# A change to a kernel

A Trainium2 kernel in raw Bass. Each change is traced through the code before it is run; then its result is given, and at the end why.

## The inputs

From the reference program:

~~~python
D_MODEL = 1024
BATCH = 1
SEQ = 512
DEPTH = 2
HEAD_DIM = 64
N_HEADS_A = 8
N_HEADS_B = 8
WIDTH_A = N_HEADS_A * HEAD_DIM
WIDTH_B = N_HEADS_B * HEAD_DIM
DILATED_CONFIGS = ((128, 1), (512, 4), (2048, 16))
SEG = 128
Q_BLOCK = 128
RET_HEADS = 4
RET_QK_DIM = D_MODEL // RET_HEADS
RET_V_DIM = 2 * D_MODEL // RET_HEADS
RET_CHUNK = 128
MLP_HIDDEN = 4 * D_MODEL
RMS_EPS = 1e-6
GN_EPS = 1e-6
EVEN_IN = 3 * WIDTH_A + 3 * WIDTH_B + N_HEADS_B
ODD_IN = 6 * D_MODEL
N_EVEN = (DEPTH + 1) // 2
N_ODD = DEPTH // 2
kernel_name = "hybrid_dilated_fox_retention_trunk"
_drawn_inputs = setup_inputs
def setup_inputs(seed: int = 0) -> dict:
    key = jax.random.key(seed)
    ks = jax.random.split(key, 12)
    f32 = jnp.float32
    out_scale = (2.0 * DEPTH) ** -0.5
    def dense(k, shape, fan_in, scale=1.0):
        return jax.random.normal(k, shape, f32) * (scale * fan_in ** -0.5)
    return {
        "x": jax.random.normal(ks[0], (BATCH, SEQ, D_MODEL), f32),
        "norm_mix_g": 1.0 + 0.02 * jax.random.normal(ks[1], (DEPTH, D_MODEL), f32),
        "norm_ffn_g": 1.0 + 0.02 * jax.random.normal(ks[2], (DEPTH, D_MODEL), f32),
        "even_w_in": dense(ks[3], (N_EVEN, D_MODEL, EVEN_IN), D_MODEL),
        "even_b_f": 2.0 + 0.5 * jax.random.normal(ks[4], (N_EVEN, N_HEADS_B), f32),
        "even_w_out": dense(ks[5], (N_EVEN, WIDTH_A + WIDTH_B, D_MODEL), WIDTH_A + WIDTH_B, out_scale),
        "odd_w_in": dense(ks[6], (N_ODD, D_MODEL, ODD_IN), D_MODEL),
        "odd_w_out": dense(ks[7], (N_ODD, 2 * D_MODEL, D_MODEL), 2 * D_MODEL, out_scale),
        "ffn_w_in": dense(ks[8], (DEPTH, D_MODEL, MLP_HIDDEN), D_MODEL),
        "ffn_w_out": dense(ks[9], (DEPTH, MLP_HIDDEN, D_MODEL), MLP_HIDDEN, out_scale),
        "final_g": 1.0 + 0.02 * jax.random.normal(ks[10], (D_MODEL,), f32),
    }
def setup_inputs(seed=0):
    import zlib
    import numpy as np
    out = dict(_drawn_inputs(seed))
    spreads = {}
    factors = {'norm_mix_g': 3.677, 'norm_ffn_g': 3.289, 'final_g': 2.927}
    for name, (base, spread) in spreads.items():
        noise = np.random.default_rng([zlib.crc32(name.encode()), seed]).standard_normal(out[name].shape)
        drawn = base * np.exp(spread * noise) if base else spread * noise
        out[name] = jnp.asarray(drawn.astype(out[name].dtype))
    for name, factor in factors.items():
        out[name] = (out[name] * factor).astype(out[name].dtype)
    return out
~~~

## The kernel

This version passes the check below. Parts that the changes do not touch are left out, as marked.

~~~python
from contextlib import ExitStack
import numpy as np
import concourse.bass as bass
from concourse import mybir
F32 = mybir.dt.float32
F32R = mybir.dt.float32r
BF16 = mybir.dt.bfloat16
ALU = mybir.AluOpType
ACT = mybir.ActivationFunctionType
P = 128
S = 512
D = 1024
TT = S // P
KT = D // P
HD = 64
WA = 512
NHEAD = 16
NFOX = 8
RH = 4
HID = 4096
CHUNKS = HID // D
EPS = 1e-6
PASSES = ((0, 0), (0, 1), (1, 0))
NEG = -1e30
BIG = 3.0e38
PAN_O = 8
PAN_END = PAN_O + 4 * RH
JOB_O = 4 * PAN_O + 1
JOB_END = JOB_O + 20 * RH
AEV_O = 24
LEV_O = 16
DEV_O = 9
# ... lines 33 to 45 stand in the diff
def use_of(g, i):
    return USES * g + i
def use_slot(g, i):
    return (USES * (g % CHUNKS) + i) % W_SLOTS
def a_slot(g, i):
    return (7 * (g % CHUNKS) + i) % A_SLOTS
def products_done(g, i, t=1):
    return 14 * g + 2 * i + t + 1
def raw_tile(i):
    return (0, 1, 2, 3, 0, 1, 0, 0, 3, 2, 1)[i]
def w1_bank(g, j):
    return (2, 3, 0, 1)[j] if g % CHUNKS == 0 and j < 4 else j % 2
E_PANELS = [("v", 0), ("qk", 0), ("qk", 1), ("qk", 2), ("v", 1), ("qk", 3), ("out", 0), ("out", 1)]
GATE_JOB = 4
GATE_COLS = 32 + NFOX
def e_bank(j):
    return j if j < 4 else j % 2
def e_first_job(n):
    return 4 * n + (1 if n >= 1 else 0)
def e_job_of(pair, which):
    panel = {0: 1, 1: 2, 2: 3, 3: 5}[pair // 2]
    return e_first_job(panel) + 2 * (pair % 2) + which
def e_lev(job):
    return e_aev(job) - (4 if job < e_first_job(4) else 8)
def e_aev(job):
    return job + 1 if job < GATE_JOB else job
STEPS = {7: [(0, None, None, None)],
         8: [(1, 0, None, None)],
         9: [(2, 1, 0, None)],
         10: [(3, 2, 1, None)],
         11: [(4, 3, 2, 0)],
         12: [(5, 4, 3, None)],
         13: [(6, 5, 4, 1)],
# ... lines 79 to 98 left out
def out_bank(j):
    return {27: 2, 28: 3}.get(j, j % 2)
def out_order(at, q):
    return (q % 2, q // 2) if isinstance(at, int) else (q // 4, q % 4)
def trunk(nc, x_in, norm_mix_g, norm_ffn_g, even_w_in, even_b_f, even_w_out, odd_w_in, odd_w_out,
# ... lines 104 to 112 left out
    with ExitStack() as ctx:
        def sb(name, shape, dt=F32):
            return ctx.enter_context(nc.sbuf_tensor(name, shape, dt))
        def sem(name):
            return ctx.enter_context(nc.semaphore(name))
        w_slots = [sb(f"w{s}", [P, 2, 4, 512], F32R) for s in range(4)]
        raw = sb("raw", [P, 4, 2, 512])
# ... lines 120 to 170 left out
        raws = [raw_flat[:, 0], raw_flat[:, 1], arena[:, 0:2048], arena[:, 2048:4096]]
        s_tmp = gain[:, :].rearrange("p (k n) -> p k n", k=4)
        LOW, HIGH = slice(0, 256), slice(256, 512)
        a_source = [hf[:, 0:4, LOW], hf[:, 4:8, LOW], s_tmp, s_tmp, hf[:, 4:8, LOW], hf[:, 0:4, HIGH],
# ... lines 175 to 181 left out
        def w_flat(slot, a, half):
            return w_slots[slot][:, a].rearrange("p k n -> p (k n)")[:, 1024 * half:1024 * half + 1024]
        def w1_part(slot, a, k):
            return w_slots[slot][:, a].rearrange("p k (h n) -> p (k h) n", h=2)[:, k]
        def residual_part(i, t):
            rows, cols = PRODUCTS[i][4]
# ... lines 188 to 197 left out
        bank = [ctx.enter_context(nc.psum_tensor(f"bank{i}", [P, 512], F32)) for i in range(8)]
# ... lines 199 to 218 left out
        wf_lo = sem("wf_lo")
        ss_ready = sem("ss_ready")
        var_ready = sem("var_ready")
        rstd_ready = sem("rstd_ready")
        xn_ready = sem("xn_ready")
        xnT_done = sem("xnT_done")
        hT_hi = sem("hT_hi")
        hT_lo = sem("hT_lo")
        gate_low = sem("gate_low")
        gate_abs = sem("gate_abs")
        gate_min = sem("gate_min")
        gate_exp = sem("gate_exp")
        gate_ln = sem("gate_ln")
        negc_ready = sem("negc_ready")
        negc_saved = sem("negc_saved")
        table_tmp = sem("table_tmp")
        table_ready = sem("table_ready")
        bias_landed = [sem(f"bias_landed{i}") for i in range(2)]
        score_done = sem("score_done")
        logit_ready = sem("logit_ready")
        prob_ready = sem("prob_ready")
        ptT_done = sem("ptT_done")
        pt_v = sem("pt_v")
        pt_s = sem("pt_s")
        pv_done = sem("pv_done")
        rden_ready = sem("rden_ready")
        o_norm = sem("o_norm")
        oT_done = sem("oT_done")
        oT_hi = sem("oT_hi")
        oT_lo = sem("oT_lo")
        m_landed = [sem(f"m_landed{i}") for i in range(8)]
        m_hi = sem("m_hi")
        m_lo = sem("m_lo")
# ... lines 252 to 258 stand in the diff
        p_done = sem("p_done")
        p_added = sem("p_added")
        rs_done = sem("rs_done")
        att_prod = sem("att_prod")
        att_hi = sem("att_hi")
        att_ready = sem("att_ready")
        ro_done = sem("ro_done")
        gn_st = sem("gn_st")
        gn_ag = sem("gn_ag")
        gn_v = sem("gn_v")
        gn_r = sem("gn_r")
        y_part = sem("y_part")
        y_ready = sem("y_ready")
        yT_done = sem("yT_done")
        yT_hi = sem("yT_hi")
        yT_lo = sem("yT_lo")
        out_saved = [sem(f"out_saved{i}") for i in range(2)]
        block = ctx.enter_context(nc.Block())
        @block.sync
        def _(sp):
            def load_x(t):
                sp.dma_start(x[:, t, :], x_tiles[t]).then_inc(x_landed[t], 16)
# ... lines 281 to 287 stand in the diff
                    sp.wait_ge(lo_split, 4 * n + c - 3)
                for e, src in enumerate(srcs):
                    dst = raw[:, c, e, :]
                    if len(src.shape) == 3:
                        dst = dst.rearrange("p (w n) -> p w n", w=2)
                    sp.dma_start(dst, src).then_inc(raw_landed[c], 16)
            def plain(w, r0, c0):
                return [w[bass.ds(r0 + P * k, P), bass.ds(c0, 512)] for k in range(KT)]
            def query_key(w, c0, width):
                return [w[P * k:P * k + P, bass.ds(c0, 2 * width)].rearrange("p (w n) -> p w n", w=2)[:, :, 0:256]
                        for k in range(KT)]
            def panel(n, srcs):
                for c in range(4):
                    quarter(n, c, srcs[2 * c:2 * c + 2])
            def e_panel(n):
                kind, i = E_PANELS[n]
                if kind == "v":
                    return plain(w_even, 0, 3 * WA * i + 2 * WA)
                if kind == "qk":
                    return query_key(w_even, 3 * WA * (i // 2) + 256 * (i % 2), WA)
                return plain(w_eout, 0, 512 * i)
            load_x(0)
            sp.dma_start(ident[:, :], c_ident).then_inc(ident_landed, 16)
            first = e_panel(0)
            quarter(0, 0, first[0:2])
            quarter(0, 1, first[2:4])
            load_x(1)
            for c in range(2, 4):
                quarter(0, c, first[2 * c:2 * c + 2])
            load_x(2)
            load_x(3)
            with nc.allow_non_contiguous_dma(reason="eight biases, one a partition"):
                for dst, src in ((causal, c_causal), (delta, c_delta), (lncount, c_lncount),
                                 (bias_f[:, :], even_b_f.rearrange("a f -> f a"))):
                    sp.dma_start(dst, src).then_inc(const_landed, 16)
            sp.dma_start(wf[:, :, :], w_even[:, 6 * WA:6 * WA + NFOX].rearrange("(k p) n -> p k n", p=P)
                         ).then_inc(wf_landed, 16)
            for n in range(1, PAN_O):
                panel(n, e_panel(n))
            sp.wait_ge(pv_done, NHEAD)
            for t in range(TT):
                load_x(t)
            def raw_half(i, half, src):
                dst = raws[i][:, 1024 * half:1024 * half + 1024]
                sp.dma_start(dst.rearrange("p (k n) -> p k n", n=src.shape[-1]), src).then_inc(m_landed[2 * i + half], 16)
            def mlp(g):
                layer, c = g // CHUNKS, g % CHUNKS
                w1, w2 = ffn_w_in[layer], ffn_w_out[layer]
                for i in range(4):
# ... lines 337 to 343 stand in the diff
                            sp.wait_ge(lo_split, 4 * ((PAN_O, PAN_END)[layer] - 1) + 2 * i + half + 1)
                        elif layer:
                            sp.wait_ge(job_done, JOB_END - 8)
                        raw_half(i, half, w1[512 * half:512 * half + 512, 1024 * c + 256 * i:1024 * c + 256 * i + 256]
                                 .rearrange("(k p) n -> p k n", p=P))
                for i, (kh, nh) in enumerate(((0, 0), (1, 0), (0, 1), (1, 1))):
                    sp.wait_ge(m_lo, 2 * use_of(g, i) + 2)
                    for half in range(2):
                        r0 = 1024 * c + 512 * kh + 256 * half
                        raw_half(i, half, w2[r0:r0 + 256, 512 * nh:512 * nh + 512].rearrange("(k p) n -> p k n", p=P))
            for g in range(CHUNKS):
                mlp(g)
            def head_qk(h):
                v = w_odd[:, 0:2 * D].rearrange("r (w n) -> r w n", w=2)
                return [v[P * k:P * k + P, :, bass.ds(256 * h, 256)] for k in range(KT)]
            def head_out(h):
                return [w_oout[bass.ds(512 * h + P * c, P), 512 * f:512 * f + 512] for c in range(4) for f in range(2)]
            panel(PAN_O, head_qk(0))
            panel(PAN_O + 1, plain(w_odd, 0, 2 * D))
            panel(PAN_O + 2, plain(w_odd, 0, 4 * D))
            with sp.Fori(1, RH) as h:
                panel(PAN_O - 1 + 4 * h, head_qk(h))
                panel(PAN_O + 4 * h, plain(w_odd, 0, 2 * D + 512 * h))
                panel(PAN_O + 1 + 4 * h, plain(w_odd, 0, 4 * D + 512 * h))
                panel(PAN_O + 2 + 4 * h, head_out(h - 1))
            panel(PAN_O + 15, head_out(RH - 1))
            for g in range(CHUNKS, 2 * CHUNKS):
                mlp(g)
            for t in range(TT - 1):
                sp.wait_ge(xn_ready, 16 + t + 1)
                sp.dma_start(out_tiles[t], xn_mlp[:, t % 2, :]).then_inc(out_saved[t % 2], 16)
            for f in range(2):
                half = slice(512 * f, 512 * f + 512)
                sp.wait_ge(xn_ready, 16 + TT + f)
                sp.dma_start(out_tiles[TT - 1][:, half], xn_mlp[:, 1, half]).then_inc(out_saved[1], 16)
            sp.wait_ge(out_saved[0], 16 * 2)
            sp.wait_ge(out_saved[1], 16 * 3)
        @block.tensor
        def _(pe):
            def job(parity, stat, mov, slot_waits, kts=KT, first=None):
                for k in range(kts):
                    slot_waits(k)
                    for n, (a, b) in enumerate(PASSES):
                        mm = pe.matmul(bank[parity][:, :] if first is None else bank[parity][0:first, :],
# ... lines 388 to 407 left out
            def first_panel():
                for half in range(2):
                    pe.wait_ge(hT_lo, 16 + 4 * half + 4)
                    for q in range(4):
                        if half == 0 and q in (1, 2):
                            turn_xn(2, 1 + q)
                        if half == 0 and q >= 2:
                            pe.wait_ge(p_added, products_done(CHUNKS - 1, 6, q - 2))
                        c = 256 * half
                        for k in range(KT):
                            if half == 0 and q == 0 and k % 2 == 0:
# ... lines 419 to 421 left out
                                               hT[b][:, k, c:c + 256],
                                               start=(k == 0 and i == 0), stop=(k == KT - 1 and i == 2))
                        if half == 1:
                            mm.then_inc(job_done, 1)
            def first_hidden(norm, g):
                turn_xn(norm, 2)
                for half in range(2):
                    pe.wait_ge(hT_lo, 8 * norm + 4 * half + 4)
                    for q in range(4):
                        if half == 0 and q == 2:
                            turn_xn(norm, 3)
                            pe.wait_ge(dev, DEV_O if norm == 1 else DEV_END)
                        c = 256 * half
                        for k in range(KT):
                            if half == 0 and q % 2 == 0 and k % 4 == 0:
                                pe.wait_ge(m_lo, 2 * use_of(g, q // 2) + k // 4 + 1)
                            for i, (a, b) in enumerate(PASSES):
                                stat = w1_part(use_slot(g, q // 2), a, k)[:, P * (q % 2):P * (q % 2) + P]
                                mm = pe.matmul(bank[w1_bank(g, q)][:, c:c + 256], stat, hT[b][:, k, c:c + 256],
                                               start=(k == 0 and i == 0), stop=(k == KT - 1 and i == 2))
                        if half == 1:
                            mm.then_inc(m_job, 1)
            def hidden(g, j):
                if j >= 2:
                    pe.wait_ge(m_relu, 8 * g + j - 1)
                else:
                    pe.wait_ge(m_relu, 8 * g - 1 + j)
                for k in range(KT):
                    if j % 2 == 0 and k % 4 == 0:
                        pe.wait_ge(m_lo, 2 * use_of(g, j // 2) + k // 4 + 1)
                    for i, (a, b) in enumerate(PASSES):
                        stat = w1_part(use_slot(g, j // 2), a, k)[:, P * (j % 2):P * (j % 2) + P]
                        mm = pe.matmul(bank[w1_bank(g, j)][:, :], stat, hT[b][:, k, :],
# ... lines 455 to 461 stand in the diff
                    pe.wait_ge(a_lo, 7 * g + i + 1)
                for k in range(4):
                    if t == 0 and k % 2 == 0:
                        pe.wait_ge(m_lo, 2 * use_of(g, 4 + i) + k // 2 + 1)
                    for n, (a, b) in enumerate(PASSES):
                        mm = pe.matmul(bank[first + t][:, :], a_ring[:, a_slot(g, i), a, k, P * t:P * t + P],
                                       w_slots[use_slot(g, 4 + i)][:, b, k, :],
                                       start=(starts and k == 0 and n == 0), stop=(k == 3 and n == 2), skip_group_check=True)
                mm.then_inc(p_done, 1)
            def mlp(g):
                if g % CHUNKS == 0:
                    first_hidden(1 if g == 0 else 3, g)
                for j in range(4 if g % CHUNKS == 0 else 0, 8):
                    hidden(g, j)
                for i in range(7):
                    for t in range(2):
                        if g == CHUNKS - 1 and i == 6:
                            if t == 0:
                                pe.wait_ge(p_added, products_done(g, 4))
                            turn_xn(2, t)
                        product(g, i, t)
            def keep_busy(count):
                for _ in range(count):
                    pe.matmul(bank[3][:, :], zeros[:, 0:P], zeros, start=True, stop=True)
            pe.wait_ge(zeros_made, 1)
            keep_busy(WARM_UP)
            pe.wait_ge(ident_landed, 16)
            def scores_unit(h, u):
                q = 3 * h + u
                ready = ((4 * h - 1), 4 * h, 4 * h + 1)[u]
                if ready > 0:
                    pe.wait_ge(logit_ready, ready)
                if u == 0:
# ... lines 495 to 565 left out
            def e_job_free(j):
                if j < 2:
                    return
                p = {29: 25, 30: 26}.get(j, j - 2)
                if p == GATE_JOB:
                    pe.wait_ge(dev, 1)
                elif p < 4 or 17 <= p < 21:
                    pe.wait_ge(aev, e_aev(p))
                elif p < 25:
# ... lines 575 to 633 left out
            def attention(h, g, v, pair, n):
# ... lines 635 to 638 left out
                elif what == 0 and h is not None:
                    scores_unit(h, u)
                elif what == 1 and u == 0 and v is not None:
                    gather_values(v)
                elif what == 2 and g is not None:
# ... lines 644 to 650 left out
            for j in range(GATE_JOB + 1, 25):
                beside(STEPS.get(j - 1, []), [(j, k) for k in range(KT)])
# ... lines 653 to 667 left out
            for g in range(CHUNKS):
                mlp(g)
            def r_free(h, stage, q):
# ... lines 671 to 676 left out
                elif stage == "v":
                    pe.wait_ge(lev, LEV_O + 8 * h + 3 + q)
                elif stage == "g":
# ... lines 680 to 683 left out
                elif q >= 2:
                    pe.wait_ge(dev, DEV_O + 8 * (h - 1) + q - 1)
                elif isinstance(h, int) and h == RH:
# ... lines 687 to 758 left out
            for g in range(CHUNKS, 2 * CHUNKS):
                mlp(g)
        @block.scalar
        def _(act):
# ... lines 763 to 767 left out
            def square_sum(norm, t):
                if norm == 0:
                    act.wait_ge(x_landed[t], 16)
                elif norm in (1, 3):
                    act.wait_ge(dev, DEV_O - (3 - t) if norm == 1 else DEV_END - (6 - 2 * t))
                elif t < 2:
                    act.wait_ge(p_added, products_done(CHUNKS * (norm // 2) - 1, 4, t))
                else:
                    act.wait_ge(p_added, products_done(CHUNKS * (norm // 2) - 1, 6, t - 2))
                if norm >= 1 or t >= 1:
                    act.wait_ge(ss_ready, 4 * norm + t)
                dump = junk_mlp if norm in (2, 4) else junk
                if norm == 4 and t >= 2:
                    act.wait_ge(half_square, 1)
                if norm == 4 and t == TT - 1:
                    nc.scalar.activation(dump[:, 0:512], x[:, t, 0:512], ACT.Square,
                                         accum_out=ssum[:, t:t + 1]).then_inc(ss_ready, 1)
                    return
                nc.scalar.activation(dump, x[:, t, :], ACT.Square, accum_out=ssum[:, t:t + 1]).then_inc(ss_ready, 1)
            def half_sum():
                act.wait_ge(p_added, products_done(2 * CHUNKS - 1, 5))
                act.wait_ge(ss_ready, 16 + TT - 2)
                act.wait_ge(var_ready, 17)
                nc.scalar.activation(junk_mlp[:, 512:D], x[:, TT - 1, 512:D], ACT.Square,
                                     accum_out=ssum[:, 0:1]).then_inc(half_square, 1)
            def hT_parts(norm, t):
                for b in range(2):
                    act.wait_ge(xnT_done, 8 * norm + 2 * t + b + 1)
                    nc.scalar.activation(hT[0][:, 4 * b:4 * b + 4, P * t:P * t + P],
                                         bank[4 + 2 * (t % 2) + b][:, :].rearrange("p (k n) -> p k n", k=4),
                                         ACT.Copy).then_inc(hT_hi, 1)
            def w_hi(g, i, half):
                use, of = use_of(g, i), raw_tile(i)
                if g % CHUNKS == 0 and i < W_SLOTS:
                    act.wait_ge(job_done, (JOB_O, JOB_END)[g // CHUNKS] - (4, 8)[g // CHUNKS] * (i < 2))
                elif i < W_SLOTS and i >= 1:
                    act.wait_ge(p_done, products_done(g - 1, i + 2))
                elif i < W_SLOTS:
                    act.wait_ge(p_done, products_done(g - 1, 2))
                elif i < W_SLOTS + 4:
# ... lines 808 to 816 stand in the diff
                                     ACT.Copy).then_inc(m_hi, 1)
            def relu(g, j):
                act.wait_ge(m_job, 8 * g + j + 1)
                if j == 0 and g:
                    act.wait_ge(a_lo, 7 * g)
                nc.scalar.activation(hf[:, j, :], bank[w1_bank(g, j)][:, :], ACT.Relu).then_inc(m_relu, 1)
            def square(g, j):
                act.wait_ge(m_relu, 8 * g + j + 1)
                nc.scalar.activation(hf[:, j, :], hf[:, j, :], ACT.Square).then_inc(m_square, 1)
            def operand_hi(g, i):
                if i >= A_SLOTS:
                    act.wait_ge(p_done, products_done(g, i - A_SLOTS))
                elif g % CHUNKS:
                    act.wait_ge(p_done, products_done(g - 1, i + 4))
                if i in (A11, A12, A22):
                    act.wait_ge(m_square, 8 * g + (4 if i == A11 else 8))
                else:
                    act.wait_ge(s_made, 4 * g + {S1: 1, S2: 2, S4: 3, S3: 4}[i])
                nc.scalar.activation(a_ring[:, a_slot(g, i), 0], a_source[i], ACT.Copy).then_inc(a_hi, 1)
            def mlp(g):
                last = g % CHUNKS == CHUNKS - 1
                for j, i in enumerate((2, 3, 4 + B11, 4 + B21, 4 + T1, None, 4 + T2, None)):
                    if j:
                        relu(g, j - 1)
                    if i is not None:
                        w_hi(g, i, 0)
                    if j:
                        square(g, j - 1)
                    if i is not None:
                        w_hi(g, i, 1)
                operand_hi(g, A11)
                relu(g, 7)
                w_hi(g, 4 + B22, 0)
# ... lines 850 to 854 left out
                w_hi(g, 4 + T3, 0)
                w_hi(g, 4 + T3, 1)
                operand_hi(g, S4)
                w_hi(g, 4 + T4, 0)
                w_hi(g, 4 + T4, 1)
# ... lines 860 to 863 left out
                elif g < CHUNKS:
# ... lines 865 to 871 left out
                elif g < CHUNKS:
# ... lines 873 to 938 left out
            for n, (kind, i) in enumerate(E_PANELS):
                for q in range(4):
# ... lines 941 to 943 left out
                    elif q < 2:
# ... lines 945 to 952 left out
                    if kind == "qk":
                        pair, which = 2 * i + q // 2, q % 2
# ... lines 955 to 958 left out
                        for head, own in enumerate(ROWS):
                            if which == 0:
# ... lines 961 to 966 left out
                    for st in STEPS.get(j, []):
# ... lines 968 to 980 left out
            for g in range(CHUNKS):
# ... lines 982 to 1010 left out
            act.wait_ge(p_done, products_done(CHUNKS - 1, 6))
# ... lines 1012 to 1026 left out
            for i in range(2):
                for half in range(2):
                    w_hi(CHUNKS, i, half)
            norm_tiles(3)
            for g in range(CHUNKS, 2 * CHUNKS):
                mlp(g)
        @block.vector
        def _(dve):
            def split(n, c, slot):
                dve.wait_ge(hi_split, 4 * n + c + 1)
                nc.vector.tensor_tensor(panel_quarter(slot, 1, c), raw[:, c], panel_quarter(slot, 0, c).bitcast(F32),
                                        ALU.subtract).then_inc(lo_split, 1)
            def variance(norm, t):
                dve.wait_ge(ss_ready, 4 * norm + t + 1)
                if norm == 4 and t == TT - 1:
                    nc.vector.tensor_tensor(ssum[:, t:t + 1], ssum[:, t:t + 1], ssum[:, 0:1],
                                            ALU.add).then_inc(sum_joined, 1)
                    dve.wait_ge(sum_joined, 1)
                nc.vector.tensor_scalar(var[:, t:t + 1], ssum[:, t:t + 1], 1.0 / D, EPS, ALU.mult,
                                        ALU.add).then_inc(var_ready, 1)
# ... lines 1047 to 1059 left out
            def hT_parts(norm, t):
                for b in range(2):
                    dve.wait_ge(hT_hi, 8 * norm + 2 * t + b + 1)
                    hi = hT[0][:, 4 * b:4 * b + 4, P * t:P * t + P].bitcast(F32)
                    nc.vector.tensor_tensor(hT[1][:, 4 * b:4 * b + 4, P * t:P * t + P],
                                            bank[4 + 2 * (t % 2) + b][:, :].rearrange("p (k n) -> p k n", k=4),
                                            hi, ALU.subtract).then_inc(hT_lo, 1)
            def residual(parity, f, t, jobs_done):
                dve.wait_ge(job_done, jobs_done)
                v = x[:, t, 512 * f:512 * f + 512]
                nc.vector.tensor_tensor(v, bank[parity][:, :], v, ALU.add).then_inc(dev, 1)
            def w_lo(g, i, half):
                dve.wait_ge(m_hi, 2 * use_of(g, i) + half + 1)
                nc.vector.tensor_tensor(w_flat(use_slot(g, i), 1, half),
                                        raws[raw_tile(i)][:, 1024 * half:1024 * half + 1024],
                                        w_flat(use_slot(g, i), 0, half).bitcast(F32), ALU.subtract).then_inc(m_lo, 1)
# ... lines 1076 to 1095 left out
            nc.vector.tensor_tensor(wf_stack[:, :, 32:GATE_COLS], wf, wf_stack[:, :, 0:NFOX].bitcast(F32),
                                    ALU.subtract).then_inc(wf_lo, 1)
            def logits(h, u):
# ... lines 1099 to 1109 left out
                for tb in UNITS[u]:
# ... lines 1111 to 1113 left out
                    nc.vector.tensor_tensor_reduce(
                        out=prob[:, h % 2, OFF[tb]:OFF[tb] + n], in0=bank[2 + (3 * h + u) % 2][:, col:col + n],
                        in1=tab, scale=-1.0, scalar=BIG, op0=ALU.add, op1=ALU.min,
# ... lines 1117 to 1136 left out
            def output_lo(pair):
                dve.wait_ge(oT_hi, pair + 1)
                nc.vector.tensor_tensor(oT[1][:, pair, :], bank[7][:, :], oT[0][:, pair, :].bitcast(F32),
                                        ALU.subtract).then_inc(oT_lo, 1)
# ... lines 1141 to 1150 left out
            for n, (kind, i) in enumerate(E_PANELS):
                for q in range(4):
# ... lines 1153 to 1155 left out
                    if kind == "qk":
                        pair, which = 2 * i + q // 2, q % 2
                        dve.wait_ge(aev, e_aev(j))
                        st, src = pair % 2, bank[j % 2]
                        for head, own in enumerate(ROWS):
                            if which == 0:
                                last = nc.vector.scalar_tensor_tensor(
                                    out=q_stack[ROWS[1 - head], st, head, :], in0=src[own, :], scalar=HD ** -0.5,
                                    in1=q_stack[own, st, head, :].bitcast(F32), op0=ALU.mult, op1=ALU.subtract)
                            else:
                                last = nc.vector.tensor_tensor(k_lo[own, st, head, :], src[own, :],
                                                               k_stack[own, st, head, :].bitcast(F32), ALU.subtract)
                        last.then_inc(lev, 1)
                    if kind == "out":
                        if i == 0:
                            dve.wait_ge(x_landed[q], 32)
                        residual(out_bank(j), i, q, j + 1)
                        if n < 7:
                            split(n + 1, q, (n + 1) % 2)
                        else:
                            w_lo(0, q // 2, q % 2)
                    if kind == "out" and i == 1:
                        variance(1, q)
                        normed(1, q)
                        if q >= 1:
                            hT_parts(1, q - 1)
                    for st in STEPS.get(j, []):
                        step(*st)
                if n == 5:
                    for st in TAIL:
                        step(*st)
                if n == 0:
                    dve.wait_ge(gate_low, 1)
                    nc.vector.scalar_tensor_tensor(out=gate[:, 0, :], in0=bank[GATE_JOB % 2][0:NFOX, :],
                                                   scalar=bias_f[:, 0:1], in1=gate[:, 2, :], op0=ALU.add,
                                                   op1=ALU.add).then_inc(dev, 1)
                    dve.wait_ge(dev, 1)
                    nc.vector.scalar_tensor_tensor(out=gate[:, 1, :], in0=gate[:, 0, :], scalar=-1.0, in1=gate[:, 0, :],
                                                   op0=ALU.mult, op1=ALU.max).then_inc(gate_abs, 1)
                    nc.vector.tensor_scalar(gate[:, 3, :], gate[:, 0, :], 0.0, None, ALU.min).then_inc(gate_min, 1)
                    dve.wait_ge(gate_min, 1)
                    dve.wait_ge(gate_ln, 1)
# ... lines 1198 to 1221 stand in the diff
                if which == S1:
# ... lines 1223 to 1235 stand in the diff
            def operand_lo(g, i):
                dve.wait_ge(a_hi, 7 * g + i + 1)
                nc.vector.tensor_tensor(a_ring[:, a_slot(g, i), 1], a_source[i], a_ring[:, a_slot(g, i), 0].bitcast(F32),
                                        ALU.subtract).then_inc(a_lo, 1)
            def add_product(g, i, t):
                dg, before = PRODUCTS[i][3]
                if g + dg >= 0:
# ... lines 1243 to 1249 stand in the diff
            def mlp(g):
                last = g % CHUNKS == CHUNKS - 1
                w_lo_both(g, 2)
# ... lines 1253 to 1264 stand in the diff
                w_lo(g, 4 + B22, 1)
                operand_sum(g, S1)
                add_product(g, 0, 0)
                add_product(g, 0, 1)
                operand_lo(g, S1)
                operand_sum(g, S2)
                operand_lo(g, S2)
                add_product(g, 1, 0)
                add_product(g, 1, 1)
                w_lo_both(g, 4 + T3)
                operand_sum(g, S4)
                operand_lo(g, S4)
                add_product(g, 2, 0)
                add_product(g, 2, 1)
                w_lo_both(g, 4 + T4)
                operand_sum(g, S3)
                operand_lo(g, S3)
                add_product(g, 3, 0)
                add_product(g, 3, 1)
                if not last:
                    w_lo_both(g + 1, 0)
                elif g < CHUNKS:
                    split(PAN_O, 0, 0)
                    split(PAN_O, 1, 0)
                operand_lo(g, A22)
                add_product(g, 4, 0)
                add_product(g, 4, 1)
                if not last:
                    add_product(g, 5, 0)
                    add_product(g, 5, 1)
                    w_lo_both(g + 1, 1)
                    add_product(g, 6, 0)
                    add_product(g, 6, 1)
                    return
                norm = 2 if g < CHUNKS else 4
# ... lines 1300 to 1324 left out
            for g in range(CHUNKS):
# ... lines 1326 to 1329 left out
            def r_lo(h, n, s, stage):
                for q in range(4):
# ... lines 1332 to 1338 left out
                    nc.vector.tensor_tensor(lo, src[:, :], hi.bitcast(F32), ALU.subtract).then_inc(lev, 1)
            def r_decay(h, table_row):
                def product(s):
# ... lines 1342 to 1349 left out
                def low(s):
                    o, n = ATT_OFF[s], S - P * s
                    dve.wait_ge(att_hi, 4 * h + s + 1)
                    nc.vector.tensor_tensor(att_parts[:, 1, o:o + n], att_tmp[:, s % 2, 0:n],
                                            att_parts[:, 0, o:o + n].bitcast(F32), ALU.subtract).then_inc(att_ready, 1)
                product(0)
                for s in range(1, 4):
                    product(s)
                    low(s - 1)
                low(3)
            def r_norm(h):
# ... lines 1361 to 1370 left out
                for t in range(4):
# ... lines 1372 to 1378 left out
                    nc.vector.tensor_scalar(gn_var[:, t:t + 1], gn_mv[:, t, 1:2], EPS, None, ALU.add).then_inc(gn_v, 1)
# ... lines 1380 to 1382 left out
                    nc.vector.scalar_tensor_tensor(out=y_sb[:, t, :], in0=bank[4 + t][:, :], scalar=gn_mv[:, t, 0:1],
                                                   in1=y_sb[:, t, :], op0=ALU.subtract,
                                                   op1=ALU.mult).then_inc(y_part, 1)
            def r_turn(h):
                for k in range(4):
                    dve.wait_ge(yT_hi, 4 * h + k + 1)
                    nc.vector.tensor_tensor(yT[1][:, k, :], bank[4 + k][:, :], yT[0][:, k, :].bitcast(F32),
                                            ALU.subtract).then_inc(yT_lo, 1)
            def r_out(n, s, jobs, norm=None):
                for q in range(8):
# ... lines 1393 to 1396 left out
                    elif q % 2 == 0:
                        w_lo(CHUNKS, q // 4, q // 2 % 2)
# ... lines 1399 to 1422 left out
            for g in range(CHUNKS, 2 * CHUNKS):
                mlp(g)
        @block.gpsimd
        def _(pool):
            nc.gpsimd.memset(arena[:, 10496:10752], 0.0).then_inc(zeros_made, 1)
            nc.gpsimd.memset(half_neg[:, :], -0.5).then_inc(half_made, 1)
            def load_gain(norm):
                if norm:
                    pool.wait_ge(xn_ready, 4 * norm)
                if norm in (2, 4):
                    pool.wait_ge(s_made, 4 * (CHUNKS * (norm // 2) - 1) + 3)
                pool.dma_start(gain[:, :], gains[norm].to_broadcast([P, D])).then_inc(gain_landed, 16)
            def inv_std(norm):
                for t in range(TT):
                    pool.wait_ge(var_ready, 4 * norm + t + 1)
                    nc.gpsimd.tensor_tensor(rstd[:, t:t + 1], var[:, t:t + 1], half_neg[:, :],
                                            ALU.pow).then_inc(rstd_ready, 1)
            load_gain(0)
            pool.wait_ge(half_made, 1)
            inv_std(0)
            load_gain(1)
            for head, own in enumerate(ROWS):
                nc.gpsimd.memset(k_lo[ROWS[1 - head], :, head, :].bitcast(F32), 0.0).then_inc(k_zeros, 1)
                pool.wait_ge(k_zeros, head + 1)
            for h in range(8):
                if h == 0:
                    pool.wait_ge(consts_made, 2)
                if h >= 2:
                    pool.wait_ge(logit_ready, 4 * (h - 1))
                nc.gpsimd.tensor_scalar(table[:, h % 2, :], delta, -(2.0 ** -(h + 1)), None,
                                        ALU.mult).then_inc(table_tmp, 1)
                pool.wait_ge(table_tmp, h + 1)
                nc.gpsimd.tensor_tensor(table[:, h % 2, :], table[:, h % 2, :], lncount,
                                        ALU.add).then_inc(table_ready, 1)
                if h == 1:
                    pool.wait_ge(negc_ready, 1)
                    pool.dma_start(negc_dram, negc).then_inc(negc_saved, 16)
            pool.wait_ge(negc_saved, 16)
            for h in range(8, 16):
                pool.wait_ge(logit_ready, 4 * (h - 1))
# ... lines 1463 to 1468 stand in the diff
            pool.dma_start(decay, c_decay).then_inc(decay_landed, 16)
            def gn_inv_std(h):
                for t in range(4):
                    pool.wait_ge(gn_v, 4 * h + t + 1)
                    nc.gpsimd.tensor_tensor(gn_rstd[:, t:t + 1], gn_var[:, t:t + 1], half_neg[:, :],
                                            ALU.pow).then_inc(gn_r, 1)
            with pool.Fori(0, RH) as h:
                gn_inv_std(h)
# ... lines 1477 to 1482 stand in the diff
        "ffn_w_in", "ffn_w_out", "final_g"]
def constants():
    p = np.arange(P)[:, None]
    j = np.arange(S)[None, :]
    eye = np.eye(P, dtype=np.float32)
    causal = np.where(np.arange(P)[None, :] > p, NEG, 0.0).astype(np.float32)
    dist = p + (S - P) - j
    count = (dist >= 0) * ((dist <= 128) * 1 + (dist % 4 == 0) + (dist % 16 == 0))
    lncount = np.where(count > 0, np.log(np.maximum(count, 1)), NEG).astype(np.float32)
    gamma = 1.0 - 2.0 ** (-5.0 - np.arange(RH, dtype=np.float32))
    log_g = np.log(gamma.astype(np.float32)).astype(np.float64)
    rel = j - p
    decay = np.where(rel[:, None, :] >= 0, np.exp(log_g[None, :, None] * np.maximum(rel, 0)[:, None, :]), 0.0) / 16.0
    return {"c_ident": eye, "c_causal": causal, "c_delta": np.maximum(dist, 0).astype(np.float32),
            "c_lncount": lncount, "c_decay": decay.astype(np.float32)}
def kernel(**inputs):
    import concourse.bacc as _bacc
    from concourse.bass_utils import run_bass_kernel_spmd as _run
    nc = _bacc.Bacc("TRN2", target_bir_lowering=False, num_devices=1)
    arrays, args = {}, []
    for name, a in [(n, inputs[n]) for n in _INS] + list(constants().items()):
        a = np.ascontiguousarray(a)
        arrays[f"in_{name}"] = a
        args.append(nc.dram_tensor(f"in_{name}", a.shape, mybir.dt.from_np(a.dtype), kind="ExternalInput").ap())
    args.append(nc.dram_tensor("out_0", (1, S, D), F32, kind="ExternalOutput").ap())
    negc_dram = nc.dram_tensor("negc_dram", (NFOX, S), F32, kind="Internal").ap()
    trunk(nc, *args, negc_dram)
    r = _run(nc, [arrays], core_ids=[0])
    return r.results[0]["out_0"]
~~~

## The check

Each version is built for the chip and then run in the instruction-level simulator with its race detector on. The run must end, and the outputs must be finite and agree with the reference within bounds. A version can fail by a data race, a semaphore race, a deadlock, NaN or inf, wrong values, a read of memory that it has not written, or a refusal by the build. The simulator fills memory that was never written with NaN and refuses most reads of bytes that still belong to an earlier tile.

## Change 1, to the kernel above

~~~diff
--- before.py
+++ after.py
@@ -33,13 +33,13 @@
 DEV_END = DEV_O + 8 * RH
 A11, A12, S1, S2, S4, S3, A22 = range(7)
 B11, B21, T1, T2, B22, T3, T4 = range(7)
-PRODUCTS = ((2, True, (-1, 6), (-1, 1), (0, 0)),
-            (6, True, (-1, 1), (0, 0), (0, 0)),
-            (4, True, (-1, 4), (-1, 5), (1, 1)),
-            (2, False, (0, 0), (-1, 4), (0, 1)),
-            (4, False, (0, 2), (0, 3), (0, 1)),
-            (2, False, (0, 3), (0, 2), (1, 1)),
-            (2, False, (0, 5), (-1, 6), (1, 0)))
+PRODUCTS = ((2, True, (-1, 6), (-1, 1), (0, 0), False),
+            (6, True, (-1, 1), (0, 0), (0, 0), False),
+            (4, True, (-1, 4), (-1, 5), (1, 1), False),
+            (2, False, (0, 0), (-1, 4), (0, 1), True),
+            (4, False, (0, 2), (0, 3), (0, 1), False),
+            (2, False, (0, 3), (0, 2), (1, 1), True),
+            (2, False, (0, 5), (-1, 6), (1, 0), False))
 USES = 4 + len(PRODUCTS)
 W_SLOTS = 5
 A_SLOTS = 3
@@ -252,7 +252,7 @@
         m_job = sem("m_job")
         m_relu = sem("m_relu")
         m_square = sem("m_square")
-        t_made = sem("t_made")
+        t_made = {i: sem(f"t_made{i}") for i in (T1, T2, T4, T3)}
         s_made = sem("s_made")
         a_hi = sem("a_hi")
         a_lo = sem("a_lo")
@@ -281,7 +281,8 @@
             def quarter(n, c, srcs):
                 if isinstance(n, int) and n == PAN_O:
                     if c < 2:
-                        sp.wait_ge(t_made, 4 * (CHUNKS - 1) + 3)
+                        sp.wait_ge(t_made[T4], 16 * CHUNKS)
+                        sp.wait_ge(m_lo, 2 * use_of(CHUNKS - 1, 4 + T2) + 2)
                     else:
                         sp.wait_ge(m_lo, 2 * use_of(CHUNKS - 1, 4 + T4) + 2)
                 elif not (isinstance(n, int) and n == 0):
@@ -337,7 +338,8 @@
                     for half in range(2):
                         if c:
                             if i == 0:
-                                sp.wait_ge(t_made, 4 * (g - 1) + 3)
+                                sp.wait_ge(t_made[T4], 16 * g)
+                                sp.wait_ge(m_lo, 2 * use_of(g - 1, 4 + T2) + 2)
                             else:
                                 sp.wait_ge(m_lo, 2 * use_of(g - 1, 4 + (None, T4, T3, B22)[i]) + 2)
                         elif i < 2:
@@ -455,7 +457,7 @@
                                        start=(k == 0 and i == 0), stop=(k == KT - 1 and i == 2))
                 mm.then_inc(m_job, 1)
             def product(g, i, t):
-                first, starts, (dg, before), _, _ = PRODUCTS[i]
+                first, starts, (dg, before), _, _, _ = PRODUCTS[i]
                 if g % CHUNKS or dg == 0:
                     pe.wait_ge(p_added, products_done(g + dg, before, t))
                 if t == 0:
@@ -808,9 +810,8 @@
                     act.wait_ge(m_job, 8 * g + 2 * (i - W_SLOTS) + 2)
                 else:
                     act.wait_ge(p_done, products_done(g, i - W_SLOTS - 4))
-                made = {4 + T1: 1, 4 + T2: 2, 4 + T4: 3, 4 + T3: 4}.get(i)
-                if made:
-                    act.wait_ge(t_made, 4 * g + made)
+                if i - 4 in (T1, T2, T4, T3):
+                    act.wait_ge(t_made[i - 4], 16 * g + 16)
                 else:
                     act.wait_ge(m_landed[2 * of + half], 16 * (2 * g + (1 if i < 4 else 2)))
                 nc.scalar.activation(w_flat(use_slot(g, i), 0, half), raws[of][:, 1024 * half:1024 * half + 1024],
@@ -1198,24 +1199,6 @@
                     nc.vector.tensor_tensor_scan(negc, gate[:, 1, :], gate[:, 3, :], 0.0, ALU.add,
                                                  ALU.subtract).then_inc(negc_ready, 1)
             hT_parts(1, TT - 1)
-            def landed(g, i):
-                for half in range(2):
-                    dve.wait_ge(m_landed[2 * i + half], 16 * (2 * g + 2))
-            def weight_sum(g, which):
-                if which == T1:
-                    landed(g, 2)
-                    dve.wait_ge(m_lo, 2 * use_of(g, 4 + B11) + 2)
-                    nc.vector.tensor_tensor(raws[0], raws[2], raws[0], ALU.subtract).then_inc(t_made, 1)
-                elif which == T2:
-                    landed(g, 3)
-                    dve.wait_ge(m_lo, 2 * use_of(g, 4 + T1) + 2)
-                    nc.vector.tensor_tensor(raws[0], raws[3], raws[0], ALU.subtract).then_inc(t_made, 1)
-                elif which == T4:
-                    dve.wait_ge(t_made, 4 * g + 2)
-                    nc.vector.tensor_tensor(raws[1], raws[1], raws[0], ALU.subtract).then_inc(t_made, 1)
-                else:
-                    dve.wait_ge(t_made, 4 * g + 3)
-                    nc.vector.tensor_tensor(raws[2], raws[3], raws[2], ALU.subtract).then_inc(t_made, 1)
             def operand_sum(g, which):
                 a11, a12 = hf[:, 0:4, LOW], hf[:, 4:8, LOW]
                 a21, a22 = hf[:, 0:4, HIGH], hf[:, 4:8, HIGH]
@@ -1223,13 +1206,13 @@
                     dve.wait_ge(m_square, 8 * g + 8)
                     if g:
                         dve.wait_ge(s_made, 4 * g)
-                    nc.vector.tensor_tensor(s_tmp, a21, a22, ALU.add).then_inc(s_made, 1)
+                    nc.vector.tensor_tensor(s_tmp, a21, a22, ALU.subtract).then_inc(s_made, 1)
                 elif which == S2:
                     dve.wait_ge(a_lo, 7 * g + S1 + 1)
                     nc.vector.tensor_tensor(s_tmp, s_tmp, a11, ALU.subtract).then_inc(s_made, 1)
                 elif which == S4:
                     dve.wait_ge(a_lo, 7 * g + S2 + 1)
-                    nc.vector.tensor_tensor(a12, a12, s_tmp, ALU.subtract).then_inc(s_made, 1)
+                    nc.vector.tensor_tensor(a12, a12, s_tmp, ALU.add).then_inc(s_made, 1)
                 else:
                     dve.wait_ge(s_made, 4 * g + 3)
                     nc.vector.tensor_tensor(a21, a11, a21, ALU.subtract).then_inc(s_made, 1)
@@ -1243,7 +1226,11 @@
                     dve.wait_ge(p_added, products_done(g + dg, before, t))
                 dve.wait_ge(p_done, products_done(g, i, t))
                 v = residual_part(i, t)
-                nc.vector.tensor_tensor(v, bank[PRODUCTS[i][0] + t][:, :], v, ALU.add).then_inc(p_added, 1)
+                product = bank[PRODUCTS[i][0] + t][:, :]
+                if PRODUCTS[i][5]:
+                    nc.vector.tensor_tensor(v, v, product, ALU.subtract).then_inc(p_added, 1)
+                else:
+                    nc.vector.tensor_tensor(v, product, v, ALU.add).then_inc(p_added, 1)
             def w_lo_both(g, i):
                 w_lo(g, i, 0)
                 w_lo(g, i, 1)
@@ -1253,12 +1240,8 @@
                 w_lo_both(g, 3)
                 w_lo_both(g, 4 + B11)
                 w_lo_both(g, 4 + B21)
-                weight_sum(g, T1)
                 w_lo_both(g, 4 + T1)
-                weight_sum(g, T2)
                 w_lo_both(g, 4 + T2)
-                weight_sum(g, T4)
-                weight_sum(g, T3)
                 operand_lo(g, A11)
                 w_lo(g, 4 + B22, 0)
                 operand_lo(g, A12)
@@ -1463,6 +1446,22 @@
                 pool.dma_start(table[:, h % 2, :], negc_dram[h - 8:h - 7, :].to_broadcast([P, S])
                                ).then_inc(bias_landed[h % 2], 16)
             inv_std(1)
+            def landed(g, i):
+                for half in range(2):
+                    pool.wait_ge(m_landed[2 * i + half], 16 * (2 * g + 2))
+            def weight_sums(g):
+                landed(g, 2)
+                pool.wait_ge(m_lo, 2 * use_of(g, 4 + B11) + 2)
+                pool.dma_start(raws[0], raws[2], accum_op=ALU.add).then_inc(t_made[T1], 16)
+                landed(g, 3)
+                pool.wait_ge(t_made[T1], 16 * g + 16)
+                pool.dma_start(raws[2], raws[3], accum_op=ALU.add).then_inc(t_made[T3], 16)
+                pool.wait_ge(m_lo, 2 * use_of(g, 4 + T1) + 2)
+                pool.dma_start(raws[0], raws[3], accum_op=ALU.add).then_inc(t_made[T2], 16)
+                pool.wait_ge(t_made[T2], 16 * g + 16)
+                pool.dma_start(raws[1], raws[0], accum_op=ALU.add).then_inc(t_made[T4], 16)
+            for g in range(CHUNKS):
+                weight_sums(g)
             load_gain(2)
             inv_std(2)
             pool.wait_ge(p_done, products_done(CHUNKS - 1, 5))
@@ -1477,6 +1476,8 @@
             pool.wait_ge(att_ready, 4 * RH)
             load_gain(3)
             inv_std(3)
+            for g in range(CHUNKS, 2 * CHUNKS):
+                weight_sums(g)
             load_gain(4)
             inv_std(4)
 _INS = ["x", "norm_mix_g", "norm_ffn_g", "even_w_in", "even_b_f", "even_w_out", "odd_w_in", "odd_w_out",
~~~

### Trace

1. The hunks in order.
 - `PRODUCTS` gains a sixth field, True for i=3 and i=5. Banks, starts, orderings and residual parts stay.
 - `t_made` becomes four semaphores.
 - SP's `quarter` (panel PAN_O, c<2) and the W1 load for i==0 now wait on `t_made[T4]` and also on `m_lo` of T2.
 - `product` unpacks six fields.
 - `w_hi` waits `t_made[i - 4] >= 16g+16`.
 - The DVE `landed` and `weight_sum` go, with their calls.
 - S1 becomes a subtract and S4 an add.
 - `add_product` may subtract from the residual.
 - Pool gains `weight_sums`: four accumulating DMAs over `raws[0..3]`, run for g=0..3 after `inv_std(1)` and for g=4..7 after `inv_std(3)`.

2. Which tile holds what. SP loads W2 as i=0..3 = (0,0),(1,0),(0,1),(1,1), so raws0=B11, raws1=B21, raws2=B12, raws3=B22. `raw_tile` gives T1→0, T2→0, B22→3, T3→2, T4→1. The new DMAs leave T1=B11+B12 in raws0, T3=B12+B22 in raws2, T2=B11+B12+B22 in raws0 and T4=B21+T2 in raws1. All match `raw_tile`.

3. Is the algebra still right with the flipped signs? S1=A21-A22, S2=A21-A22-A11, S4=A12+S2, S3=A11-A21.
 - Winograd's form with A12, A22, B12 and B21 negated yields C11, -C12, C21, -C22. Its sums are S1, S2, S3 as here and S4'=-S4; T1'=-T1, with T2, T3, T4 as here.
 - U2=A11·B11+S2·T2, and U3=U2+S3·T3.
 - C12=-U2+S1·T1+S4·B22; C22=-U3+S1·T1; C21=U3+A22·T4; C11=A11·B11+A12·B21.

4. The code against that.
 - i=0 bank 2 starts with A11B11 and adds to (0,0). i=1 bank 6 adds A12B21 to (0,0). C11 holds.
 - i=2 bank 4 starts with S1T1 and adds to (1,1).
 - i=3 accumulates on bank 2, giving U2, and subtracts from (0,1).
 - i=4 accumulates on bank 4, giving S1T1+S4B22, and adds to (0,1). C12 holds.
 - i=5 makes bank 2 U3 and subtracts from (1,1). C22 holds.
 - i=6 makes bank 2 U3+A22T4 and adds to (1,0). C21 holds.
 As a check of one coefficient, C12 needs A11B12: -U2 contributes -(A11B11)+A11(B11+B12+B22), and S4B22 contributes -A11B22; the sum is A11B12.

5. The subtract operand order: `tensor_tensor(v, v, product, ALU.subtract)` is v-product, with one PSUM input, which the Trainium skill's PSUM page allows for VectorE. The in-place write is elementwise. The `before` chain (i=4 behind i=3, i=5 behind i=2) is kept.

6. Legality of the DMAs. They are issued from gpsimd, source and destination F32 in SBUF, [128, 2048] each. The Trainium skill's DMA page gives accumulate to SWDGE only, so this is the right queue; no cast and no PSUM is involved.

7. T1's DMA, g=0. Does it overwrite B11 while hi or lo still reads it? `wait_ge(m_lo, 2*use_of(0,4)+2)` is 10. DVE's `w_lo` runs uses 0,1,2,3,4 in order, so 10 means both halves of B11's lo are done, and each followed its `m_hi`. `landed(0,2)` needs 32 on m_landed[4] and [5], which is W1 plus W2. For g=3 these are 2*37+2=76 and 128. raws0 is free and raws2 is filled.

8. T3's DMA writes raws2, which T1's DMA reads. The DMA page warns that queue order does not order them; `wait_ge(t_made[T1], 16 * g + 16)` does. `landed(g, 3)` covers raws3. No engine reads raws2 between B12's landing and T3's hi.

9. T2's DMA updates raws0 and waits for `m_lo` of T1 (14 at g=0), after T1's hi and lo reads. T3's DMA may still be in flight; both only read raws3 and write different tiles.

10. T4's DMA updates raws1 from raws0 after `t_made[T2]`. B21's readers: `m_lo` of T1 follows that of B21 (use 5 before use 6), so they are finished. ACT's reads of T2 in raws0 run beside T4's read, which conflicts with nothing.

11. Reloads at g+1. raws0 waits `t_made[T4] >= 16*g` with g the new chunk, hence the previous sum has read it, and `m_lo` of T2 releases the engine reads. raws1 waits for `m_lo` of T4. raws2 waits for `m_lo` of T3, whose hi waited `t_made[T3]`.
 Does raws3's wait on `m_lo` of B22 cover T3's DMA read? Not alone, but SP has already passed the i=1 and i=2 waits in order, so T3's DMA has completed.

12. The layer change. Quarters c<2 of PAN_O are raws0: they wait 64 on `t_made[T4]` plus T2's lo. Quarters c>=2 are raws1, behind T4's lo. The decay load on Pool follows `p_done` of product (3,5), which used T3. Other arena owners lie partly in left-out lines, but anything behind product 4's `p_added` is behind DVE's T3 and T4 lo.

13. Semaphores. Could two DMAs be in flight on one? T1 and T2 are waited by Pool itself. T3 and T4 of chunk g precede SP's reloads for g+1, which precede the next `landed`. So each `t_made` has one DMA in flight. `m_landed[4..7]` cannot advance past Pool's wait, since the next loads depend on T3's lo. For g=4 the target is 80, reached after the fifth chunk.

14. Can it deadlock? T1 needs B11's lo and B12, and SP's load of B12 needs only W1 use 2's lo. Of the four sums' DMAs, ACT's `w_hi` T1 needs T1's only. T2 needs T1's lo, which DVE now does directly after B21. T4 needs T2's DMA, not its lo. Pool reaches `load_gain(2)` after T4 of g=3 is issued, while its own wait is s_made 15, from later in chunk 3. In layer 1 the sums sit after `inv_std(3)`, before any chunk-4 need, and ahead of `load_gain(4)`. No cycle.

15. Removed DVE waits: `w_lo` of T1, T2, T3, T4 and B22 takes its landing through `m_hi`, since ACT waited on `t_made` or `m_landed`. In `w_hi`, i-4 for i=0..3 is negative and B11, B21, B22 give 0, 1, 4, so only T uses take the new branch.

16. Operand sums: S4 reads s_tmp after S2's lo and writes a12 long after A12's lo, in the same order as before. The sign alone changed.

17. Weighing: the riskiest access is T3's accumulate into raws2 and its read of raws3, closed by the `t_made[T1]` wait and SP's in-order reload waits. The signs agree in all four quadrants. The forecast is a pass, with small doubt over builder treatment of an SBUF-to-SBUF accumulate.

Verdict before the run: it passes the check (chance of passing: 86 in 100).

### Result

The version passed the check. It also gave the right result on a Trainium2 chip.

## Why change 1 passed

A near version failed with a data race:

~~~text
RaceCondition: Single-core race (core 0)
WRITE(raw) without proper synchronization with prior op READ(raw) which is DVE instruction #310, but this WRITE is only synchronized with DVE instructions through #309. The current op is SDMA packets on HWDGE queue of SP (qSPDynamicHW) engines 0,1,2,3,4,5,6,7,8,9,10,11,12,13,14,15 (#94 on engine 0).
Prior Instruction I-9446 : DVE TensorTensor wait:S[m_hi]>=15 out=[dt.float32r@w2_set+2048:[[4096, 128], [1, 1024]]] in=[dt.float32@raw_set:[[4096, 128], [1, 1024]], dt.float32@w2_set:[[4096, 128], [1, 1024]]] op=AluOpType.subtract  update:S[m_lo]++1
[cut]
~~~

From that version to this one:

~~~diff
--- before.py
+++ after.py
@@ -283,4 +283,5 @@
                     if c < 2:
                         sp.wait_ge(t_made[T4], 16 * CHUNKS)
+                        sp.wait_ge(m_lo, 2 * use_of(CHUNKS - 1, 4 + T2) + 2)
                     else:
                         sp.wait_ge(m_lo, 2 * use_of(CHUNKS - 1, 4 + T4) + 2)
@@ -339,4 +340,5 @@
                             if i == 0:
                                 sp.wait_ge(t_made[T4], 16 * g)
+                                sp.wait_ge(m_lo, 2 * use_of(g - 1, 4 + T2) + 2)
                             else:
                                 sp.wait_ge(m_lo, 2 * use_of(g - 1, 4 + (None, T4, T3, B22)[i]) + 2)
~~~

Four in-place sums on `raws` moved from DVE to DMAs queued by Pool. The easiest place to break was the reload of `raws[0]`. Before the change DVE ran `w_lo_both(g, 4 + T2)` ahead of `weight_sum(g, T4)`, so `t_made` also showed that DVE had finished reading T2. Now Pool issues T4's DMA after `pool.wait_ge(t_made[T2], 16 * g + 16)`. T4's completion therefore shows the T2 sum and T4's own read and, through the `m_lo` wait ahead of T2's DMA, DVE's work up to T1's lo, but nothing about DVE's read of T2.

The passing version adds `sp.wait_ge(m_lo, 2 * use_of(g - 1, 4 + T2) + 2)`. For g=1 that is 2*7+2=16, both halves of T2's lo.

The near version lacked that wait and its counterpart in `quarter`. Its message names a WRITE(raw) on SP's queue against DVE's read with `wait:S[m_hi]>=15`. That is 2*7+0+1, the first half of T2's `w_lo`, and its output slot 7 % 5 = 2 fits `w2_set`. The write is likely the chunk 1 load into `raws[0]`. The rule is the message's: a write must be ordered after the earlier read. The code shows which wait does it.

The accumulates are ordered by completion semaphores, as the DMA page asks. The sign changes agree with the two subtracting products. The chip run also gave the right result.

The trace in hindsight. The forecast was right. Step 11 decided it: `m_lo` of T2 releases the engine reads of `raws[0]`, exactly what the near version lacked; step 12 covers the same wait at PAN_O. Step 13 is false where, speaking of `m_landed`, it says "For g=4 the target is 80": `16 * (2 * g + 2)` gives 160, while 80 is the `t_made` value. The conclusion survives. Step 17 ranked T3's accumulate as riskiest; the near run shows that the T2 reload had the thinner cover. Step 12's remark on other arena owners rested partly on left-out lines. The result settles the doubt about the builder accepting an SBUF-to-SBUF accumulate, and the chip run gave right values with it.

To carry over. When an in-place update moves from a compute engine to a DMA on another queue, list the reads that the engine's program order used to put before the update's semaphore, and check that whoever overwrites the buffer now waits for each of them.
